# A change to a kernel

A Trainium2 kernel in raw Bass. Each change is traced through the code before it is run; then its result is given, and at the end why.

## The inputs

From the reference program:

~~~python
D_MODEL = 1024
BATCH = 1
SEQ = 512
DEPTH = 2
N_MIXERS = 2
HEAD_DIM = 128
N_MAIN_HEADS = 12
N_MEM_HEADS = 4
N_MEM = 256
INNER = (N_MAIN_HEADS + N_MEM_HEADS) * HEAD_DIM
MAIN_W = N_MAIN_HEADS * HEAD_DIM
MEM_W = N_MEM_HEADS * HEAD_DIM
RET_KEY_DIM = HEAD_DIM // 2
BLOCK_Q = 128
RET_CHUNK = 128
ROPE_BASE = 10000.0
EPS = 1e-6
NEG = -1e30
FOX_IN = 3 * MAIN_W + N_MAIN_HEADS + MEM_W + INNER
RET_IN = 2 * N_MAIN_HEADS * RET_KEY_DIM + MAIN_W + MEM_W + INNER
N_FOX = len(range(0, DEPTH, N_MIXERS))
N_RET = len(range(1, DEPTH, N_MIXERS))
DEPTH_2 = 1
CHUNK = 64
CONV_A_GROUPS = 8
CONV_A_GROUP_DIM = D_MODEL // 16
CONV_A_DIM = CONV_A_GROUPS * CONV_A_GROUP_DIM
CONV_A_WIDTH = 3
DN_HEADS = 4
DN_HEAD_DIM = D_MODEL // 8
DN_DIM = DN_HEADS * DN_HEAD_DIM
DN_CONV_WIDTH = 4
MIX_DIM = CONV_A_DIM + DN_DIM
IN_PROJ_DIM = 3 * CONV_A_DIM + 4 * DN_DIM + 2 * DN_HEADS
N_GROUPS = 4
EXPERTS_PER_GROUP = 8
N_EXPERTS = N_GROUPS * EXPERTS_PER_GROUP
TOP_K = 2
def setup_inputs(seed=0):
    out = dict(first_inputs(seed))
    for name, value in second_inputs(seed + 1).items():
        if name != "x":
            out[name + "_2"] = value
    return out
def setup_inputs(seed=0):
    import zlib
    import numpy as np
    out = dict(_drawn_inputs(seed))
    spreads = {}
    factors = {'mem_norm_g': 6.966}
    for name, (base, spread) in spreads.items():
        noise = np.random.default_rng([zlib.crc32(name.encode()), seed]).standard_normal(out[name].shape)
        drawn = base * np.exp(spread * noise) if base else spread * noise
        out[name] = __import__('jax').numpy.asarray(drawn.astype(out[name].dtype))
    for name, factor in factors.items():
        out[name] = (out[name] * factor).astype(out[name].dtype)
    return out
~~~

## The kernel

This version passes the check below. Parts that the changes do not touch are left out, as marked.

~~~python
import concourse.bass as bass
from concourse import mybir
from contextlib import ExitStack
F32 = mybir.dt.float32
F32R = mybir.dt.float32r
I32 = mybir.dt.int32
ALU = mybir.AluOpType
ACT = mybir.ActivationFunctionType
AX = mybir.AxisListType
P = 128
S = 512
D = 1024
NT = S // P
KD = D // P
# ... lines 15 to 23 left out
C_ID, C_ONE, C_TRI, C_STRI, C_CM, C_CMT, C_PERM, C_BD, C_LVL = [P * n for n in range(9)]
# ... lines 25 to 28 left out
PANEL = 2048
RAW, SPLIT = 2, 3
# ... lines 31 to 33 left out
CAP = 64
NOV = (2 * S - 1) // CAP
NB = NE + NOV + 1
NSLOT = 18
# ... lines 38 to 50 left out
PANELS = panel_order()
PANEL_NO = {ej: n for n, ej in enumerate(PANELS)}
SLOT_USES = [len(range(s, len(PANELS), NSLOT)) for s in range(NSLOT)]
R_W4, R_W8, R_I32, R_J, R_END = 0, 4, 12, 12, 44
def make_schedule():
    panels, steps, units = [], [], []
# ... lines 57 to 159 left out
def program(nc, A, out):
    panels, steps, units = make_schedule()
    NSTEP, NPANEL, NUNIT = len(steps), len(panels), len(units)
# ... lines 163 to 167 left out
    pieces = []
# ... lines 169 to 211 left out
    with ExitStack() as ctx:
# ... lines 213 to 318 left out
        m_a, _ = at("m_a", [P, 6, PANEL], offset=o_aux)
        m_b, _ = at("m_b", [P, 8, PANEL], offset=o_w)
        m_c, _ = at("m_c", [P, 2, PANEL], offset=o_hT + 16384)
        o_m = o_aux + 4 * 6 * PANEL
        m_d, _ = at("m_d", [P, PANEL], offset=o_m)
        m_e, _ = at("m_e", [P, PANEL], offset=o_c + 4 * C_TRI)
# ... lines 325 to 333 left out
        xT, _ = at("xT", [P, 2, KD, P], offset=o_hT + 8192)
        def next_pair(e):
            if e == 1:
                return 1
# ... lines 338 to 346 stand in the diff
        xn_b, _ = at("xn_b", [P, 2, D], offset=o_f)
# ... lines 348 to 356 stand in the diff
        di, _ = at("di", [P, 8], I32, offset=oi + 32)
        ix, _ = at("ix", [P, NB, 2], I32, offset=oi + 64)
# ... lines 359 to 367 left out
        assert o_tg + 64 + 8 * NB + 4 * NE <= oi + 4 * KD * N_END
        OH, _ = at("OH", [P, NT, 2 * P], offset=o_hT + 8192 + 4 * KD * P)
# ... lines 370 to 411 left out
        PJ = [ctx.enter_context(nc.psum_tensor(f"PJ{i}", [P, D], F32)) for i in range(2)]
        PB = [ctx.enter_context(nc.psum_tensor(f"PB{i}", [P, S], F32)) for i in range(4)]
        PS, PT, PO = PB[0:2], PB[2], PB[3]
        def sem(name):
            return ctx.enter_context(nc.semaphore(name))
# ... lines 417 to 425 left out
        lo_done = sem("lo_done")
        mm_done = sem("mm_done")
        freed_act = sem("freed_act")
        freed_dve = sem("freed_dve")
        freed = {"act": freed_act, "dve": freed_dve}
# ... lines 431 to 479 left out
        m_full = [sem(f"m_full{i}") for i in range(NSLOT)]
        hn_st = [sem("hn_st0"), sem("hn_st1")]
        (r_mm, r_g, r_e, r_E, r_rk, r_dst, r_ov, r_tab, r_sc, r_ix, r_i2, r_set) = [
            sem(n) for n in ("r_mm", "r_g", "r_e", "r_E", "r_rk", "r_dst", "r_ov", "r_tab", "r_sc",
                             "r_ix", "r_i2", "r_set")]
        m_mm, x_tr, x_ca, x_cd = [sem(n) for n in ("m_mm", "x_tr", "x_ca", "x_cd")]
        x_g = [sem("x_g0"), sem("x_g1")]
        h_th, h_sl, h_mid, h_tr, h_cp, y_ev = [sem(n) for n in ("h_th", "h_sl", "h_mid", "h_tr", "h_cp", "y_ev")]
        r_oh, r_hc, r_x1, r_xc = sem("r_oh"), sem("r_hc"), sem("r_x1"), sem("r_xc")
# ... lines 489 to 523 left out
        def _(sp):
            sp.dma_start(xn[:], A["mem"].rearrange("(t p) d -> p t d", p=P)).then_inc(s_mem, 16)
            sp.dma_start(cst[:, C_ID:C_ID + P], A["cst"][:, C_ID:C_ID + P]).then_inc(s_id, 16)
            kv_back = [n for n, pn in enumerate(panels) if pn["layer"] == 1][0]
            for n, pn in enumerate(panels):
                if n == kv_back:
                    sp.wait_ge(v_done, 16)
                    sp.wait_ge(s_kv, 16)
                    sp.dma_start(kmT[:], A["scr_kv"][:, 0:NMEM * NM].rearrange("p (a b) -> p a b", a=NMEM)
                                 ).then_inc(s_kv, 16)
                    sp.dma_start(vm[:], A["scr_kv"][:, NMEM * NM:].rearrange("p (a b) -> p a b", a=2)
                                 ).then_inc(s_kv, 16)
                if n == 1:
                    sp.wait_ge(s_mem, 16)
                if n == 2:
                    sp.dma_start(x[:], A["x"].rearrange("(t p) d -> p t d", p=P)).then_inc(s_x, 16)
                if n == 4:
                    sp.dma_start(cst[:, C_ONE:], A["cst"][:, C_ONE:]).then_inc(s_cst, 16)
                    sp.dma_start(wn_raw[:], A["wn"].rearrange("(k p) n -> p k n", p=P)).then_inc(s_const, 16)
                    sp.dma_start(fb, A["rows"].broadcast_to([P, 20])).then_inc(s_const, 16)
                    sp.dma_start(vecs, A["vecs"]).then_inc(s_const, 16)
                    sp.dma_start(rowc, A["rowc"].broadcast_to([P, R_END])).then_inc(s_const, 16)
                if n >= RAW:
                    sp.wait_ge(hi_done, pieces[n - RAW])
                    sp.wait_ge(lo_done, pieces[n - RAW])
                sp.dma_start(w_raw[:, n % RAW, :], A["w_all"][n]).then_inc(raw_full[n % RAW], 16)
            def load_panel(e, j, n, full):
                one = slice(e, e + 1) if isinstance(e, int) else bass.ds(e, 1)
                sp.dma_start(m_slot(n), A["w_moe"][one, j].rearrange("o p n -> p (o n)")).then_inc(full, 16)
            sp.wait_ge(y_fin, 4)
            sp.wait_ge(mm_done, gdn_step)
            for n, (e, j) in enumerate(PANELS):
# ... lines 556 to 567 stand in the diff
            sp.wait_ge(r_ov, 1)
            with sp.register("sp_nov") as r:
                sp.reg_load(r, ov[0:1, NOV:NOV + 1])
                with sp.If(sp.snap(r) > 0):
                    sp.wait_ge(m_mm, len(PANELS))
                    for b in range(NOV):
                        with sp.register(f"sp_e{b}") as re:
                            sp.reg_load(re, ov[0:1, b:b + 1])
                            e = nc.s_assert_within(sp.snap(re), 0, NE - 1)
                            for j in range(6):
                                if b:
                                    sp.wait_ge(m_mm, len(PANELS) + 2 * b - (j < 4))
                                load_panel(e, j, j, m_full[j])
            for t in (1, 2, 3, 0):
                if t:
                    sp.wait_ge(s_x1, 4 + t)
                else:
                    sp.wait_ge(f_out, 1)
                sp.dma_start(out[0, t * P:(t + 1) * P, :], x[:, t, :]).then_inc(s_out, 16)
            sp.wait_ge(s_out, 64)
# ... lines 588 to 592 left out
        def _(pool):
# ... lines 594 to 630 left out
            pool.dma_start(A["scr_tab"].rearrange("(p b) o -> p b o", p=CAP), ix[0:CAP, :, :]).then_inc(r_tab, 16)
            for t in range(NT):
                pool.wait_ge(n_xn, tiles_before[6] + t + 1)
                pool.dma_start(A["scr_h"][t * P:(t + 1) * P, :], xn_t(6, t)).then_inc(hn_st[t % 2], 16)
# ... lines 635 to 637 left out
                pool.indirect_dma_start(A["scr_tab"], bass.IndirectOffsetOnAxis(ap=di[:, n:n + 1], axis=0),
                                        tg[:, n, :], None).then_inc(r_sc, 16)
            pool.wait_ge(r_sc, 128)
# ... lines 641 to 647 stand in the diff
            pool.wait_ge(r_set, 4)
            pool.wait_ge(r_i2, 2)
            def gather(rows, buf, at, done):
                pool.indirect_dma_start(xs[0:rows, buf, :], None, A["scr_h"],
                                        bass.IndirectOffsetOnAxis(ap=at, axis=0),
                                        bounds_check=S - 1, oob_is_err=False).then_inc(done, 16)
            for p in range(2, NPAIR):
# ... lines 655 to 661 stand in the diff
                with pool.If(pool.snap(r) > 0):
                    pool.wait_ge(x_tr, NPAIR)
                    for b in range(NOV):
                        if b:
                            pool.wait_ge(x_tr, NPAIR + b)
                        gather(CAP, 0, ix[0:CAP, NE + b, 0:1], x_g[0])
# ... lines 668 to 672 left out
        def _(act):
# ... lines 674 to 681 left out
            def split_hi(n, j):
                cnt = panels[n]["n"]
                w = PANEL // cnt
                if j == 0:
                    act.wait_ge(raw_full[n % RAW], raw_count[n])
                    if n >= SPLIT:
                        act.wait_ge(mm_done, panel_end(n - SPLIT))
                act.activation(w_hi[:, n % SPLIT, j * w:(j + 1) * w], w_raw[:, n % RAW, j * w:(j + 1) * w],
                               ACT.Copy).then_inc(hi_done, 1)
            def norm_squares(n):
# ... lines 692 to 701 left out
                for t in range(nt):
                    if n == 5:
                        act.wait_ge(s_x1, t + 1)
                    elif n == 4:
                        act.wait_ge(freed_dve, dve_freed_layer[n // 2 - 1] - (NT - 1 - t))
# ... lines 707 to 709 left out
            def norm_hi(n):
                kind, nt = NORMS[n]
                dst = mT_hi if kind == "mem" else hT_hi
                for q in range(2 * nt):
                    t, hf = q // 2, q % 2
                    act.wait_ge(n_tr, 2 * tiles_before[n] + q + 1)
                    act.activation(dst[:, 4 * hf:4 * hf + 4, t * P:(t + 1) * P],
                                   PB[q % 4][:].rearrange("p (a b) -> p a b", a=4), ACT.Copy).then_inc(n_hi, 1)
            def narrow_out(n, w):
                act.wait_ge(nr_mm, n + 1)
                act.activation(nT[0:w, :], PB[1][0:w, :], ACT.Copy).then_inc(nr_sb, 1)
# ... lines 721 to 725 left out
            def forget_out():
                act.wait_ge(f_cum, 1)
                act.activation(negc[:], PB[1][0:NMAIN, :], ACT.Copy, scale=-1.0).then_inc(f_sc, 1)
            def slot(k, layer):
# ... lines 730 to 734 left out
                if in_layer(k - 1, layer) and units[k - 1]["kind"] != "ret":
# ... lines 736 to 739 left out
                    act.activation(pT[:, (k - 1) % 2, 0:un["w"]], PT[:, 0:un["w"]], ACT.Copy).then_inc(t_copied, 1)
# ... lines 741 to 752 left out
            def evacuate(s):
# ... lines 754 to 757 left out
                act.wait_ge(mm_done, s + 1)
                if kind in ("cq", "ck", "cv"):
# ... lines 760 to 764 left out
                    act.activation(sg[:, m % 2, 3:3 + S], pj[:, 0:S], ACT.Copy).then_inc(freed_act, 1)
                    return
                if kind == "ah":
                    if st["half"]:
                        act.wait_ge(q_fin, 9 + c)
                    act.activation(hb[:, c, :], pj[:, 0:S], ACT.Copy).then_inc(freed_act, 1)
                    return
                if kind == "gz":
                    act.wait_ge(freed_dve, z_freed[tz_before[s] - 1])
# ... lines 774 to 776 left out
                if kind == "kmT":
                    m = 2 * st["half"] + c
                    dst = kvS[:, m * NM:(m + 1) * NM] if st["src"] else kmT[:, m, :]
                    act.activation(dst, pj[:, 0:NM], ACT.Copy).then_inc(freed_act, 1)
                    return
                if kind == "vm":
# ... lines 783 to 785 left out
                    act.activation(dst, pj[:, 0:256], ACT.Copy).then_inc(freed_act, 1)
                    if s == last_kv_step:
                        act.wait_ge(freed_act, st["freed"][1])
                        act.dma_start(A["scr_kv"], kvS[:]).then_inc(s_kv, 16)
                    return
                if kind == "z":
                    if tz_before[s]:
                        act.wait_ge(freed_dve, z_freed[tz_before[s] - 1])
# ... lines 794 to 798 left out
                if kind == "q":
                    act.activation(qT[:, g % 2, c, :], pj[:, 0:S], ACT.Copy).then_inc(freed_act, 1)
                elif kind == "k":
                    act.activation(kT[:, g % 2, c, :], pj[:, 0:S], ACT.Copy).then_inc(freed_act, 1)
                elif kind == "v":
                    act.activation(v[:, g % 2, 2 * c:2 * c + 2, :].rearrange("p a b -> p (a b)"), pj[:, 0:S],
                                   ACT.Copy).then_inc(freed_act, 1)
# ... lines 806 to 861 left out
            def delta_net():
# ... lines 863 to 872 left out
                def key_rows(c):
                    act.wait_ge(g_tr, 5 + c)
                    act.activation(kg[:, c, :], PJ[c // 2][:, (c % 2) * S:(c % 2 + 1) * S],
                                   ACT.Copy).then_inc(g_kr, 1)
# ... lines 877 to 884 left out
                for l in range(1, NLVL):
                    if l == 2:
                        act.activation(gbr, gbr, ACT.Exp).then_inc(g_eg, 1)
                    if l < NLVL - 1:
                        act.wait_ge(g_LT, 4)
                        for c in range(4):
                            if l >= 3:
                                act.wait_ge(g_umm, 4 * (l - 2) + c + 1)
                            act.activation(lt_odd(l + 1)[:, c, :].rearrange("p (q w) -> p q w", w=2 << l),
                                           half(LT[:, c, :], l + 1, 1), ACT.Copy).then_inc(g_col, 1)
                        for c in range(4):
                            act.wait_ge(g_tup, 4 * l + c + 1)
                            act.activation(U[:, c, 256:S].rearrange("p (q w) -> p q w", w=2 << l),
                                           half(T_[:, c, :], l + 1, 1), ACT.Copy).then_inc(g_col, 1)
                    for c in range(4):
                        act.wait_ge(g_tt, 4 * l + c + 1)
                        bank = PJ[c // 2][:, (c % 2) * S:(c % 2 + 1) * S]
                        if l < NLVL - 1:
                            act.activation(TT[:, c, 0:256], bank[:, 256:S], ACT.Copy).then_inc(g_T, 1)
                        else:
                            act.activation(TT[:, c, :], bank, ACT.Copy).then_inc(g_T, 1)
                def key_sums(c):
                    act.wait_ge(g_nmm, c + 1)
                    act.activation(nw[:, c, :], PB[c][:], ACT.Copy).then_inc(g_nw, 1)
                key_sums(0)
                key_sums(1)
                for c in range(4):
# ... lines 912 to 914 left out
                    act.activation(ob[:, :, c * P:(c + 1) * P], PJ[1][:, S:2 * S].rearrange("p (h n) -> p h n", h=4),
                                   ACT.Copy).then_inc(g_oe, 1)
# ... lines 917 to 925 left out
            def y_high(h):
                act.wait_ge(y_t, h + 1)
                act.activation(yb_hi[:, h, :], gz[:, h, :], ACT.Copy).then_inc(y_sd, 1)
# ... lines 929 to 942 left out
            def tile_squares(n, t):
                if t == 0:
                    act.wait_ge(n_ms, sums_before[n])
                if n == 1:
                    act.wait_ge(s_x, 16)
                elif n == 5:
                    act.wait_ge(s_x1, t + 1)
                else:
                    act.wait_ge(freed_dve, dve_freed_layer[n // 2 - 1] - (NT - 1 - t))
                link(act.activation(junk_r[:], x[:, t, :], ACT.Square, accum_out=ss[:, t:t + 1]))
                act.activation(sd[:, t:t + 1], ss[:, t:t + 1], ACT.Sqrt, scale=1.0 / D, bias=epst).then_inc(n_sd, 1)
            def self_squares(t):
                act.wait_ge(freed_dve, dve_freed_layer[1] - (NT - 1 - t))
# ... lines 956 to 958 left out
            def tile_hi(n, t):
                dst = rT_hi if n == 6 else hT_hi
                for hf in range(2):
                    act.wait_ge(n_tr, 2 * (tiles_before[n] + t) + hf + 1)
                    act.activation(dst[:, 4 * hf:4 * hf + 4, t * P:(t + 1) * P],
                                   tile_bank(n, t, hf)[:].rearrange("p (a b) -> p a b", a=4),
                                   ACT.Copy).then_inc(n_hi, 1)
            def tile_norm(n):
                tile_squares(n, 0)
                tile_squares(n, 1)
                for t in range(NT):
                    tile_hi(n, t)
                    if t + 2 < NT:
                        tile_squares(n, t + 2)
            for s, st in enumerate(steps):
# ... lines 974 to 1007 left out
                if L == 1 and s >= last_o[1]:
                    c = s - last_o[1]
                    self_squares(c)
                    if c:
                        tile_squares(5, c - 1)
                if L == 0 and s in (0, 1, 3, 5):
                    tile_squares(1, (s + 1) // 2)
                if L == 0 and s in (2, 4, 6, 8):
                    tile_hi(1, s // 2 - 1)
                if s == narrow_step - 3:
                    act.wait_ge(s_const, 64)
                    act.activation(wn_hi[:], wn_raw[:], ACT.Copy).then_inc(s_wn, 1)
# ... lines 1020 to 1023 left out
                if L == 2:
# ... lines 1025 to 1027 left out
                    if s == gdn_step - 3:
                        decay_exp(0)
                        decay_exp(1)
# ... lines 1031 to 1037 stand in the diff
                act.activation(nT[0:36, ts], (PB[1], PJ[0])[t % 2][0:36, ts], ACT.Copy).then_inc(nr_sb, 1)
            for t in range(NT):
                router_logits_out(t)
            act.wait_ge(r_mm, 1)
# ... lines 1042 to 1046 left out
            def x_copy_act(buf, bank=PB[0][:]):
                return act.activation(xT[:, buf, 0:4, :].rearrange("p a b -> p (a b)"), bank, ACT.Copy)
            def tanh_half(i):
                return act.activation(th[:, i, :], PJ[0][:, S * i:S * i + 256], ACT.Tanh, scale=0.5)
            def mT_copy(i):
# ... lines 1052 to 1059 stand in the diff
                act.wait_ge(m_mm, PANEL_NO[e, 5] + 1)
                if e >= 2:
                    act.wait_ge(c_mm, 4 * (e // 2))
                y_copy(e % 2).then_inc(y_ev, 1)
            for e in range(NE + 1):
# ... lines 1065 to 1067 left out
                if e == 1:
                    act.wait_ge(x_tr, 2)
                    x_copy_act(1).then_inc(x_ca, 1)
                if e and e != NE - 1:
                    down_out(e - 1)
                if e < NE:
                    act.wait_ge(m_mm, PANEL_NO[e, 3] + 1)
                    if e >= 2:
                        act.wait_ge(h_mid, e - 1)
                    tanh_half(e % 2).then_inc(h_th, 1)
# ... lines 1078 to 1084 stand in the diff
                    act.wait_ge(x_tr, p + 1)
                    x_copy_act(p % 2).then_inc(x_ca, 1)
            with act.register("act_nov") as r:
                act.reg_load(r, ov[0:1, NOV:NOV + 1])
                with act.If(act.snap(r) > 0):
                    with act.Fori(0, NOV) as b:
                        act.wait_ge(x_tr, b + (NPAIR + 1))
                        x_copy_act(0).then_inc(x_ca, 1)
                        act.wait_ge(m_mm, b * 2 + (len(PANELS) + 1))
# ... lines 1094 to 1096 left out
                        act.wait_ge(m_mm, b * 2 + (len(PANELS) + 2))
# ... lines 1098 to 1101 left out
            for t in range(NT):
                act.wait_ge(c_add, 8 * (NPAIR - 1) + 2 * t + 2)
                link(act.activation(PJ[t % 2][:], x[:, t, :], ACT.Square, accum_out=ss[:, t:t + 1]))
# ... lines 1105 to 1108 left out
            act.activation(x[:, 0, :], xs[:, 1, :], ACT.Copy, scale=rstd[:, 0:1]).then_inc(f_out, 1)
        @block.vector
        def _(dve):
# ... lines 1112 to 1116 left out
            def split_lo(n, j):
                cnt = panels[n]["n"]
                w = PANEL // cnt
                dve.wait_ge(hi_done, (pieces[n - 1] if n else 0) + j + 1)
                dve.tensor_tensor(w_lo[:, n % SPLIT, j * w:(j + 1) * w], w_raw[:, n % RAW, j * w:(j + 1) * w],
                                  w_hi[:, n % SPLIT, j * w:(j + 1) * w].bitcast(F32),
                                  ALU.subtract).then_inc(lo_done, 1)
# ... lines 1124 to 1226 left out
            def split_head(un):
                L, g, h = un["layer"], un["g"], un["h"]
                par = g % 2
                if h == 0 and g >= 2:
                    dve.wait_ge(mm_done, panel_end(o_panel[(L, g - 2)]))
# ... lines 1232 to 1375 left out
            def delta_net():
# ... lines 1377 to 1388 left out
                for l in range(1, NLVL):
# ... lines 1390 to 1395 left out
                    for c in range(4):
# ... lines 1397 to 1402 left out
                        else:
                            dve.tensor_tensor(even_cols(T_[:, c, :], l), even_cols(T_[:, c, :], l),
                                              parity_banks(PJ[c // 2][:], c, l), ALU.add).then_inc(g_tup, 1)
# ... lines 1406 to 1422 left out
                for c in range(4):
# ... lines 1424 to 1427 left out
                    if c < 3:
                        dve.wait_ge(g_smm, c + 1)
                        if c == 0:
                            dve.tensor_copy(SS[:, 1, :], PJ[1][:, 0:S]).then_inc(g_se, 1)
                            decayed_queries(3)
                        else:
# ... lines 1434 to 1436 left out
                            dve.tensor_tensor(new, new, PJ[1][:, 0:S], ALU.add).then_inc(g_se, 1)
# ... lines 1438 to 1460 left out
            def tile_scale(n, t):
# ... lines 1462 to 1476 left out
                dve.scalar_tensor_tensor(xn_t(n, t), x[:, t, :], rstd[:, t:t + 1], gain[:],
# ... lines 1478 to 1485 left out
            def tile_lo(n, t):
                hi, lo = (rT_hi, rT_lo) if n == 6 else (hT_hi, hT_lo)
                for hf in range(2):
                    dve.wait_ge(n_hi, 2 * (tiles_before[n] + t) + hf + 1)
                    dve.tensor_tensor(lo[:, 4 * hf:4 * hf + 4, t * P:(t + 1) * P],
                                      tile_bank(n, t, hf)[:].rearrange("p (a b) -> p a b", a=4),
                                      hi[:, 4 * hf:4 * hf + 4, t * P:(t + 1) * P].bitcast(F32),
                                      ALU.subtract).then_inc(n_lo, 1)
# ... lines 1494 to 1503 stand in the diff
            for s, st in enumerate(steps):
                L = st["layer"]
                if s == 0 or steps[s - 1]["layer"] != L:
                    if L == 1:
                        tile_rest(3)
                    if L == 2:
                        self_scale(3)
                        tile_lo(5, 0)
                        tile_scale(5, 2)
                        tile_lo(5, 1)
                        tile_scale(5, 3)
                        tile_lo(5, 2)
                        tile_lo(5, 3)
# ... lines 1517 to 1606 left out
            dve.wait_ge(r_mm, 1)
# ... lines 1608 to 1636 left out
            def pair_onehot(first):
                for t in range(NT):
                    for i in (first, first + 1):
                        dve.tensor_scalar(OH[:, t, i * CAP:(i + 1) * CAP], toks[:, 0:CAP], F["r01"][:, t, i:i + 1],
                                          F["E"][:, t, i:i + 1], ALU.is_equal, ALU.mult).then_inc(r_oh, 1)
# ... lines 1642 to 1653 left out
            link(dve.tensor_scalar(ovc, cnt, -1.0 - HALF, 1.0 / CAP, ALU.add, ALU.mult))
# ... lines 1655 to 1660 left out
            link(dve.tensor_scalar(qk_, rk, -HALF, 1.0 / CAP, ALU.add, ALU.mult))
            link(dve.tensor_scalar(qk_, qk_, ROUND, -ROUND, ALU.add, ALU.add))
            link(dve.scalar_tensor_tensor(rk, qk_, -float(CAP), rk, ALU.mult, ALU.add))
# ... lines 1664 to 1667 left out
            tt(blk, blk, ek, ALU.add)
            link(dve.scalar_tensor_tensor(tq, rk, float(NB), blk, ALU.mult, ALU.add))
            dve.tensor_copy(di[:], tq).then_inc(r_dst, 1)
# ... lines 1671 to 1677 stand in the diff
            link(dve.tensor_reduce(cx[:, 0:NOV], c7, AX.X, ALU.add))
            link(dve.tensor_scalar(cx[:, 0:NOV], cx[:, 0:NOV], float(NE - 1), None, ALU.min))
            link(dve.tensor_copy(cx[:, NOV:NOV + 1], ovi[:, NE - 1:NE]))
            dve.tensor_copy(ov[:], cx).then_inc(r_ov, 1)
            def hidden_silu(i):
                return dve.scalar_tensor_tensor(sg_[:, i, :], th[:, i, :], 1.0, PJ[0][:, S * i:S * i + 256],
                                                ALU.add, ALU.mult)
            def hidden_mid(i, b):
                gate_ = hg01[:, b:b + 1] if b < 2 else hg[:, b:b + 1]
                return dve.scalar_tensor_tensor(mid[:, i, :], sg_[:, i, :], gate_,
                                                PJ[0][:, S * i + 256:S * i + S], ALU.mult, ALU.mult)
            def slot_rows(i, b):
                dve.tensor_scalar(G[:, i, :], toks[:], ixf[:, b:b + 1], None, ALU.is_equal).then_inc(h_G, 1)
            def y_low(i):
                dve.tensor_tensor(yl[:, i, :], PJ[1][:, S * i:S * i + S], yh[:, i, :].bitcast(F32),
                                  ALU.subtract).then_inc(y_lo, 1)
            def add_tile(n, t, banks):
# ... lines 1695 to 1697 left out
                for c in range(2):
                    xc = x[:, t, c * S:(c + 1) * S]
                    dve.tensor_tensor(xc, xc, banks[c][:], ALU.add).then_inc(c_add, 1)
            def sum_banks(t):
                return PB[0:2] if t % 2 == 0 else PB[2:4]
            def table_out():
                dve.wait_ge(r_ix, 32)
                for par in range(2):
                    rows = slice(par * CAP, par * CAP + CAP)
# ... lines 1707 to 1718 left out
            for e in range(NE + 1):
# ... lines 1720 to 1723 left out
                        add_tile(NPAIR - 2, t, sum_banks(t))
                if e == NE:
                    dve.wait_ge(y_ev, NE)
# ... lines 1727 to 1733 stand in the diff
                    table_out()
                if 0 < e < NE - 1:
                    dve.wait_ge(y_ev, e)
                    y_low((e - 1) % 2)
                dve.wait_ge(h_th, e + 1)
                hidden_silu(e % 2).then_inc(h_sl, 1)
                dve.wait_ge(h_sl, e + 1)
# ... lines 1741 to 1747 stand in the diff
                if e == NE - 1:
                    add_tile(NPAIR - 2, NT - 1, sum_banks(NT - 1))
                    dve.wait_ge(c_mm, 4 * (NPAIR - 1))
# ... lines 1751 to 1755 left out
                if p > 1:
                    dve.wait_ge(x_tr, p + 1)
                    x_copy_dve(p % 2).then_inc(x_cd, 1)
# ... lines 1759 to 1761 left out
            with dve.register("dve_nov") as r:
                dve.reg_load(r, ov[0:1, NOV:NOV + 1])
                with dve.If(dve.snap(r) > 0):
                    with dve.Fori(0, NOV) as b:
# ... lines 1766 to 1774 left out
                        dve.wait_ge(x_tr, b + (NPAIR + 1))
                        x_copy_dve(0).then_inc(x_cd, 1)
# ... lines 1777 to 1802 left out
        def _(pe):
# ... lines 1804 to 1806 left out
            def norm_transpose(n):
                kind, nt = NORMS[n]
                for q in range(2 * nt):
                    t, hf = q // 2, q % 2
# ... lines 1811 to 1847 left out
            def products(s, middle):
# ... lines 1849 to 1851 left out
                if c == 0:
                    pe.wait_ge(lo_done, pieces[n])
                if s >= 2:
                    who, cnt = steps[s - 2]["freed"]
                    pe.wait_ge(freed[who], cnt)
# ... lines 1857 to 2010 left out
            def delta_net():
# ... lines 2012 to 2020 left out
                pe.wait_ge(freed_dve, steps[gdn_step - 1]["freed"][1])
# ... lines 2022 to 2161 left out
            def tile_transpose(n, t):
# ... lines 2163 to 2167 left out
                if n == 5:
                    for hf in range(2):
                        if t or hf:
                            pe.wait_ge(n_lo, 2 * tiles_before[5] + max(2 * t + hf - 2, 0))
                        for a in range(4):
                            k = 4 * hf + a
                            last = pe.transpose(tile_bank(n, t, hf)[:, a * P:(a + 1) * P],
# ... lines 2175 to 2185 stand in the diff
                        last = pe.transpose(tile_bank(n, t, hf)[:, a * P:(a + 1) * P],
                                            xn_t(n, t)[:, k * P:(k + 1) * P], ident)
                    last.then_inc(n_tr, 1)
            def router_logits(t):
                ts = slice(t * P, (t + 1) * P)
                pe.wait_ge(n_lo, 2 * (tiles_before[6] + t + 1))
                for k in range(KD):
                    last = mm3(pe, (PB[1], PJ[0])[t % 2][0:36, ts], (wn_hi[:, k, N_R:N_R + 36], wn_lo[:, k, N_R:N_R + 36]),
                               (rT_hi[:, k, ts], rT_lo[:, k, ts]), k == 0, k == KD - 1)
                last.then_inc(nr_mm, 1)
# ... lines 2196 to 2200 left out
            for s, st in enumerate(steps):
# ... lines 2202 to 2241 left out
                if s >= 1 and steps[s - 1]["kind"] == "rqk":
                    pe.wait_ge(rr_ready, rope_no(s - 1) + 1)
                    pe.matmul(PJ[(s - 1) % 2][:, S:2 * S], cst[:, C_PERM:C_PERM + P],
# ... lines 2245 to 2250 left out
                if L == 2:
                    sums(s - 1)
                    head_roots(s)
                    if s == gdn_step:
                        y_sums()
# ... lines 2256 to 2263 stand in the diff
            router_logits(2)
            router_columns(1)
            router_logits(3)
            router_columns(2)
            router_columns(3).then_inc(r_mm, 1)
# ... lines 2269 to 2282 left out
            def pair_transpose(buf):
                for k in range(KD):
# ... lines 2285 to 2309 left out
            def combine(n, t, banks, experts):
                parts = [(i, y) for i in experts for y in (yh, yl)]
                for m, (i, y) in enumerate(parts):
                    for c in range(2):
                        rows = slice(c * CAP, (c + 1) * CAP)
                        last = pe.matmul(banks[c][:], G[rows, i, t * P:(t + 1) * P], y[rows, i, :],
                                         start=(m == 0), stop=(m == len(parts) - 1))
                last.then_inc(c_mm, 1)
            def pair_combine(p, t):
                if t == 0:
                    pe.wait_ge(y_lo, 2 * p + 2)
                    pe.wait_ge(h_G, 2 * p + 2)
                    pe.wait_ge(x_ca, min(p + 3, NPAIR))
                    pe.wait_ge(x_cd, min(p + 3, NPAIR))
# ... lines 2324 to 2326 left out
                return PB[0:2] if t % 2 == 0 else PB[2:4]
            def panel_ready(n):
                pe.wait_ge(m_full[n % NSLOT], 16 * (n // NSLOT + 1))
# ... lines 2330 to 2336 stand in the diff
                pe.wait_ge(x_cd, p)
                if p >= 3:
                    pe.wait_ge(c_add, 8 * (p - 2))
                pair_transpose(p % 2).then_inc(x_tr, 1)
            F01 = fld["g01"]
# ... lines 2342 to 2362 stand in the diff
                for t in range(NT):
                    last = pe.matmul(PB[2 + c][:], OH[:, t, P:2 * P], xn_t(6, t)[:, c * S:(c + 1) * S],
                                     start=(t == 0), stop=(t == NT - 1))
                last.then_inc(r_x1, 1)
            def gate_up(e, j):
                n = PANEL_NO[e, j]
                panel_ready(n)
                gate_up_panel(j, n, e % 2, e // 2 % 2, e % 2).then_inc(m_mm, 1)
# ... lines 2371 to 2377 left out
            def down(e, j):
# ... lines 2379 to 2382 left out
                        pe.wait_ge(y_lo, e - 1)
                n = PANEL_NO[e, 4 + j]
# ... lines 2385 to 2391 stand in the diff
                    pe.wait_ge(h_mid, e - 1)
                for j in range(3):
                    if j == 2 and e:
# ... lines 2395 to 2401 stand in the diff
                if e:
                    down(e - 1, 0)
# ... lines 2404 to 2420 left out
            with pe.register("pe_nov") as r:
                pe.reg_load(r, ov[0:1, NOV:NOV + 1])
                with pe.If(pe.snap(r) > 0):
                    with pe.Fori(0, NOV) as b:
                        pe.wait_ge(x_g[0], b * 16 + 8 * NPAIR)
                        pe.wait_ge(c_add, b * 8 + 8 * NPAIR)
                        pair_transpose(0).then_inc(x_tr, 1)
                        pe.wait_ge(x_ca, b + (NPAIR + 1))
                        pe.wait_ge(x_cd, b + (NPAIR + 1))
                        pe.wait_ge(h_mid, b + NE)
                        for j in range(4):
                            pe.wait_ge(m_full[j], b * 16 + 16 * (SLOT_USES[j] + 1))
                            last = gate_up_panel(j, j, 0, 0, 0)
                        last.then_inc(m_mm, 1)
# ... lines 2435 to 2440 left out
                        for j in range(2):
                            pe.wait_ge(m_full[4 + j], b * 16 + 16 * (SLOT_USES[4 + j] + 1))
                            last = down_panel(j, 4 + j, 0)
                        last.then_inc(m_mm, 1)
# ... lines 2445 to 2517 left out
~~~

## The check

Each version is built for the chip and then run in the instruction-level simulator with its race detector on. The run must end, and the outputs must be finite and agree with the reference within bounds. A version can fail by a data race, a semaphore race, a deadlock, NaN or inf, wrong values, a read of memory that it has not written, or a refusal by the build. The simulator fills memory that was never written with NaN and refuses most reads of bytes that still belong to an earlier tile.

## Change 1, to the kernel above

~~~diff
--- before.py
+++ after.py
@@ -338,9 +338,13 @@
             return e // 2 + 1 if e >= 2 and e % 2 == 0 and e // 2 + 1 < NPAIR else 0
         def m_slot(n):
             s = n % NSLOT
-            if s < 14:
-                return m_a[:, s, :] if s < 6 else m_b[:, s - 6, :]
-            return m_c[:, s - 14, :] if s < 16 else (m_d, m_e)[s - 16][:]
+            if s < 6:
+                return m_a[:, s, :]
+            if s < 12:
+                return m_b[:, (NPANEL - 3 + (s - 6) // 2) % SPLIT + SPLIT * (s % 2), :]
+            if s in (12, NSLOT - 1):
+                return (m_d if s == 12 else m_e)[:]
+            return m_b[:, s - 7, :] if s < 15 else m_c[:, s - 15, :]
         rb, _ = at("rb", [P, 2048], offset=o_hT)
         rT_hi, _ = at("rT_hi", [P, KD, S], F32R, offset=o_hT + 16384)
         rT_lo, _ = at("rT_lo", [P, KD, S], F32R, offset=o_w + 49152)
@@ -348,9 +352,13 @@
         junk_r, _ = at("junk_r", [P, D], offset=o_s + 8192)
         def xn_t(n, t):
             return xn[:, t % 2, :] if t < 2 or n != 6 else xn_b[:, t - 2, :]
+        def row_bank(q):
+            return PB[2 + q][:, 0:256] if q < 2 else PJ[1][:, (q - 2) * S:(q - 2) * S + 256]
         def tile_bank(n, t, hf):
             if n == 5:
                 return PB[(0, 2, 3)[(2 * t + hf) % 3]]
+            if n == 6 and t == 2:
+                return PJ[1][:, hf * S:(hf + 1) * S]
             return PB[2 + hf if n == 6 else (2 * t + hf) % 4]
         oi = 16512 + 4 * C_END + 4 * NT * D + 4 * D
         ti, _ = at("ti", [P, NT], I32, offset=oi)
@@ -556,12 +564,16 @@
                 if n == 5:
                     sp.wait_ge(mm_done, o2_first + 8)
                 if n == 6:
+                    sp.wait_ge(mm_done, NSTEP - 2 * NT)
+                if n == 8:
+                    sp.wait_ge(mm_done, NSTEP - NT)
+                if n == 10:
                     sp.wait_ge(mm_done, NSTEP)
+                if n == 13:
+                    sp.wait_ge(r_mm, 1)
                 if n == 17:
                     sp.wait_ge(r_rk, 1)
                     sp.wait_ge(r_set, 3)
-                if n == 12:
-                    sp.wait_ge(r_mm, 1)
                 if n >= NSLOT:
                     sp.wait_ge(m_mm, n - NSLOT + 1)
                 load_panel(e, j, n, m_full[n % NSLOT])
@@ -641,7 +653,7 @@
             for par in range(2):
                 pool.dma_start(ix[par * CAP:par * CAP + CAP, :, :],
                                A["scr_tab"].rearrange("(p b) o -> p b o", p=CAP)).then_inc(r_ix, 16)
-            pool.wait_ge(r_x1, 2)
+            pool.wait_ge(r_x1, 5)
             pool.wait_ge(hn_st[0], 16 * NT // 2)
             pool.wait_ge(hn_st[1], 16 * NT // 2)
             pool.memset(xs[:, 0, :], 0.0).then_inc(r_set, 1)
@@ -655,7 +667,7 @@
                 if p >= 3:
                     pool.wait_ge(x_tr, p - 1)
                 gather(P, p % 2, ix2[:, p:p + 1], x_g[p % 2])
-            pool.wait_ge(m_mm, 12 + NSLOT * (SLOT_USES[12] - 1) + 1)
+            pool.wait_ge(m_mm, 13 + NSLOT * (SLOT_USES[13] - 1) + 1)
             pool.dma_start(g_end[:], A["gains"][5:6, :].broadcast_to([P, D])).then_inc(s_gain, 16)
             with pool.register("pool_nov") as r:
                 pool.reg_load(r, ov[0:1, NOV:NOV + 1])
@@ -1031,7 +1043,13 @@
                     if s == gdn_step - 2:
                         decay_exp(2)
                         decay_exp(3)
-            tile_norm(6)
+            tile_squares(6, 0)
+            tile_squares(6, 1)
+            tile_hi(6, 0)
+            tile_squares(6, 2)
+            tile_squares(6, 3)
+            for t in range(1, NT):
+                tile_hi(6, t)
             def router_logits_out(t):
                 ts = slice(t * P, (t + 1) * P)
                 act.wait_ge(nr_mm, 3 + t)
@@ -1052,8 +1070,10 @@
                 return act.activation(mT[:, i, :], PJ[1][:, S * i:S * i + 256], ACT.Copy)
             def y_copy(i):
                 return act.activation(yh[:, i, :], PJ[1][:, S * i:S * i + S], ACT.Copy)
-            act.wait_ge(x_tr, 1)
-            x_copy_act(0, PB[2][:]).then_inc(x_ca, 1)
+            for q in range(3):
+                act.wait_ge(r_x1, q + 1)
+                act.activation(xT[:, 0, 2 * q:2 * q + 2, :].rearrange("p a b -> p (a b)"), row_bank(q),
+                               ACT.Copy).then_inc(r_xc if q < 2 else x_ca, 1)
             act.wait_ge(hn_st[0], 16 * NT // 2)
             act.wait_ge(hn_st[1], 16 * NT // 2)
             def down_out(e):
@@ -1078,7 +1098,7 @@
                 if e == NE - 1:
                     down_out(e - 1)
                 if e == 0:
-                    act.wait_ge(r_x1, 1)
+                    act.wait_ge(r_x1, 4)
                     act.activation(xs[:, 1, 0:S], PB[2][:], ACT.Copy).then_inc(r_xc, 1)
                 p = next_pair(e)
                 if p > 1:
@@ -1494,10 +1514,12 @@
             def tile_stage(n, c):
                 if c >= 1:
                     tile_scale(n, c - 1)
-                if c >= 2:
+                if c == 2 or (c == 3 and n != 6):
                     tile_lo(n, c - 2)
             def tile_rest(n):
                 tile_scale(n, NT - 1)
+                if n == 6:
+                    tile_lo(n, 1)
                 tile_lo(n, 2)
                 tile_lo(n, 3)
             dve.memset(epst, EPS).then_inc(s_set, 1)
@@ -1671,7 +1693,7 @@
             def x_copy_dve(buf, bank=PB[1][:]):
                 return dve.tensor_copy(xT[:, buf, 4:8, :].rearrange("p a b -> p (a b)"), bank)
             dve.wait_ge(x_tr, 1)
-            x_copy_dve(0, PB[3][:]).then_inc(x_cd, 1)
+            dve.tensor_copy(xT[:, 0, 6:8, :].rearrange("p a b -> p (a b)"), row_bank(3)).then_inc(x_cd, 1)
             c7 = cmp7.rearrange("p (j e) -> p j e", j=NOV)
             tt(c7, ovi.unsqueeze(1).broadcast_to([P, NOV, NE]),
                rowc[:, R_J:R_J + NOV].unsqueeze(2).broadcast_to([P, NOV, NE]), ALU.is_le)
@@ -1727,7 +1749,7 @@
                     y_low((NE - 1) % 2)
                     break
                 if e == 1:
-                    dve.wait_ge(r_x1, 2)
+                    dve.wait_ge(r_x1, 5)
                     dve.tensor_copy(xs[:, 1, S:2 * S], PB[3][:]).then_inc(r_xc, 1)
                     dve.wait_ge(x_tr, 2)
                     x_copy_dve(1).then_inc(x_cd, 1)
@@ -1741,7 +1763,7 @@
                 if e >= 2:
                     dve.wait_ge(h_tr, e - 1)
                 if e == 0:
-                    dve.wait_ge(m_mm, 1)
+                    dve.wait_ge(m_mm, PANEL_NO[0, 3] + 1)
                     dve.tensor_scalar(hg01, PB[0][:, 0:2], 0.5, None, ALU.mult).then_inc(r_hc, 1)
                     dve.wait_ge(r_hc, 1)
                 hidden_mid(e % 2, e).then_inc(h_mid, 1)
@@ -2175,11 +2197,13 @@
                                                 xn_t(n, t)[:, k * P:(k + 1) * P], ident)
                         last.then_inc(n_tr, 1)
                     return
-                back = 1 if n == 6 else 2
+                back = 1 if n == 6 and t == 1 else 2
+                if n == 6 and t == 2:
+                    pe.wait_ge(freed_dve, steps[NSTEP - 1]["freed"][1])
                 if n == 1 and t == 0:
                     pe.wait_ge(n_lo, 2 * tiles_before[1])
                 for hf in range(2):
-                    if t >= back:
+                    if t >= back and not (n == 6 and t == 2):
                         pe.wait_ge(n_lo, 2 * (tiles_before[n] + t - back) + hf + 1)
                     for a in range(4):
                         k = 4 * hf + a
@@ -2256,8 +2280,8 @@
                     if s == last_o2 + 2:
                         tile_transpose(6, 0)
             tile_transpose(6, 1)
+            router_logits(0)
             tile_transpose(6, 2)
-            router_logits(0)
             tile_transpose(6, 3)
             router_logits(1)
             router_columns(0)
@@ -2330,7 +2354,7 @@
             def transpose_next(p):
                 if p == 1:
                     pe.wait_ge(r_hc, 1)
-                    pe.wait_ge(r_xc, 2)
+                    pe.wait_ge(r_xc, 4)
                 else:
                     pe.wait_ge(x_g[p % 2], 16 * (p // 2))
                 pe.wait_ge(x_ca, p)
@@ -2342,21 +2366,24 @@
             for t in range(NT):
                 pe.wait_ge(n_xn, tiles_before[6] + t + 1)
             keep_clock(PB[2], 4)
-            def pair_rows(p, banks):
-                for t in range(NT):
-                    pe.wait_ge(r_oh, 2 * t + 2)
-                    for k in range(KD):
-                        last = pe.matmul(banks[k // 4][:, (k % 4) * P:(k % 4 + 1) * P],
-                                         xn_t(6, t)[:, k * P:(k + 1) * P], OH[:, t, p * P:(p + 1) * P],
-                                         start=(t == 0 and k % 4 == 0), stop=(t == NT - 1 and k % 4 == 3))
-                last.then_inc(x_tr, 1)
-            pair_rows(0, (PB[2][:], PB[3][:]))
-            pe.wait_ge(r_oh, 2 * NT + 1)
-            for i in range(2):
-                for t in range(NT):
-                    for c in range(2):
-                        pe.matmul(PB[0][c * CAP:(c + 1) * CAP, i:i + 1], OH[:, t, i * CAP:(i + 1) * CAP],
-                                  F01[:, t, i:i + 1], start=(t == 0), stop=(t == NT - 1))
+            def first_rows(q):
+                for k in range(2 * q, 2 * q + 2):
+                    for t in range(NT):
+                        if k == 0:
+                            pe.wait_ge(r_oh, 2 * t + 2)
+                        last = pe.matmul(row_bank(q)[:, (k % 2) * P:(k % 2 + 1) * P],
+                                         xn_t(6, t)[:, k * P:(k + 1) * P], OH[:, t, 0:P],
+                                         start=(t == 0), stop=(t == NT - 1))
+                last.then_inc(r_x1 if q < 3 else x_tr, 1)
+            def first_gates():
+                pe.wait_ge(r_oh, 2 * NT + 1)
+                for i in range(2):
+                    for t in range(NT):
+                        for c in range(2):
+                            pe.matmul(PB[0][c * CAP:(c + 1) * CAP, i:i + 1], OH[:, t, i * CAP:(i + 1) * CAP],
+                                      F01[:, t, i:i + 1], start=(t == 0), stop=(t == NT - 1))
+            first_rows(0)
+            first_rows(1)
             def second_rows(c):
                 if c == 0:
                     pe.wait_ge(r_oh, 4 * NT)
@@ -2385,7 +2412,7 @@
                 panel_ready(n)
                 down_panel(j, n, e % 2).then_inc(m_mm, 1)
             for e in range(NE):
-                if e % 2 == 0:
+                if e % 2 == 0 and e:
                     pe.wait_ge(x_ca, e // 2 + 1)
                     pe.wait_ge(x_cd, e // 2 + 1)
                 if e >= 2:
@@ -2395,7 +2422,16 @@
                         hidden_turn(e - 1)
                     if j == 2 and e == 1:
                         second_rows(1)
+                    if e == 0 and j < 2:
+                        pe.wait_ge(r_xc, j + 1)
+                    if e == 0 and j == 2:
+                        pe.wait_ge(x_ca, 1)
                     gate_up(e, j)
+                    if e == 0 and j < 2:
+                        first_rows(j + 2)
+                    if e == 0 and j == 2:
+                        first_gates()
+                        pe.wait_ge(x_cd, 1)
                     if e % 2 and e >= 3 and j % 2 == 0:
                         pair_combine((e - 3) // 2, j)
                         pair_combine((e - 3) // 2, j + 1)
~~~

### Trace

1. Hunks in order.
   - `m_slot`: new slot-to-buffer map over m_a, m_b, m_c, m_d, m_e.
   - `row_bank` is added, and `tile_bank` sends tile (6,2) to PJ[1].
   - SP waits: n=6, 8, 10, 13 (`mm_done`, `r_mm`).
   - Pool: `r_x1` 2→5; the gain wait moves from slot 12 to 13.
   - ACT: order of squares and hi for norm 6; three copies into xT buffer 0; `r_x1` 1→4.
   - DVE: `tile_lo(6,1)` moves to `tile_rest`; a quarter copy; `r_x1` 2→5; the `m_mm` wait for hg01.
   - PE: transpose guards, order of `router_logits(0)`, `r_xc` 2→4, `first_rows`/`first_gates` replace `pair_rows`, and new waits in expert 0.

2. Is the slot map one-to-one? Slots 0-5 are m_a. Slots 6..11 give base (NPANEL-3+0,0,1,1,2,2)%3, plus 0 for even and 3 for odd slots, so all of m_b[0..5]. Slot 12 is m_d, 13 and 14 are m_b[6] and m_b[7], 15 and 16 are m_c[0] and m_c[1], 17 is m_e. All 18 are distinct and no index leaves its tile.

3. Are they free when loaded? m_b is 8 panels of 8192 bytes at o_w. rT_lo at `o_w + 49152` is m_b[6:8]. The first six fit w_hi (3) and w_lo (3), in either order; their declarations are left out. Slots 6 and 7 then hold hi and lo of panel NPANEL-3. Two later panels with NT tile steps each end at NSTEP, so `mm_done >= NSTEP - 2*NT` means that panel has been read. Slots 8 and 9 use NSTEP-NT, and 10 and 11 use NSTEP. The existing `o2_first + 8` and the last NT frees being one per tile agree with four steps per panel. No later split rewrites these residues.

4. Slots 13, 14 (rT_lo) and 15, 16 (rT_hi) come after `r_mm` at n=13. m_e stays behind `r_rk`. m_d now loads at n=12 with `mm_done NSTEP` but without `r_mm`. Does router data live at o_m? The declarations at lines 325-333 and the aux map are left out; no printed tile shows an overlap. This stays open.

5. Gain: old slot 12 was m_b[6], and new slot 13 is m_b[13-7]=m_b[6]. With 192 panels SLOT_USES[13]=10, so the wait is 13+162+1=176. Its last panel is 175 and the next would be 193. The count holds.

6. Norm 6, ACT against DVE against PE. ACT: squares 0, 1, hi 0, squares 2, 3, hi 1, 2, 3. DVE: scale 0; scale 1, lo 0; scale 2; scale 3, lo 1, 2, 3. PE: T0 during the steps, then T1, logits 0, T2, T3, logits 1. ACT squares 3 needs the last `freed_dve`, which needs the PE products and what DVE does before it (scale 0; scale 1, lo 0); lo 0 needs hi 0, already earlier on ACT. DVE scale 3 needs squares 3. hi 1 needs T1, and T1 needs lo 0, already earlier on DVE. T2 needs scale 2. T3 needs scale 3 and lo 1, which needs hi 1. There is no cycle. The increments of `n_hi` and `n_lo` keep tile order, so each count names the intended tile.

7. Banks: T1 overwrites PB[2], PB[3] with back=1, waiting for lo(0,hf). T3 has back=2, waiting for 2*(tb+1)+hf+1, the DVE read of tile 1 from the same bank. The ACT read precedes that by `n_hi`. T2 goes to PJ[1] and waits for the final step's `freed_dve`, so whichever parity the last step had, PJ[1] is drained. The DVE is the evacuator of these last steps, as the squares' waits on `dve_freed_layer` show.

8. `router_logits(0)` earlier: it waits for `n_lo` of tile 0 and writes PB[1], a bank no norm-6 transpose uses. ACT reads it later through `nr_mm 3+t`, with the order of logits unchanged. `router_columns` is left out, so whether it writes PJ[1] while tile 2 is read cannot be settled. The later choice of PB[2], PB[3] and PJ[1] avoids PB[0] and PB[1], but proves nothing.

9. `first_rows(q)`: k=2q, 2q+1, each a complete group over t before the next start. The Trainium skill's PSUM page says a `first_mm` clears the bits of the whole bank in its quadrants but not data. The first group is complete when the second starts, so values survive. k=0 walks `r_oh` 2, 4, 6, 8; later k need nothing more.

10. Before first_rows(0), `router_logits(3)` required `n_lo` of tile 3, so PB[2], PB[3] and tile 2's PJ[1] have been read. first_rows(2) and (3) fill PJ[1] banks 0 and 1, separate banks, so ACT reading q=2 does not meet PE writing q=3.

11. Semaphores: `r_x1` gets 1, 2, 3 from q=0..2, then 4 and 5 from `second_rows`. ACT waits 1, 2, 3, then 4; DVE and Pool wait 5. `r_xc`: ACT q0=1, q1=2; ACT's xs copy and DVE's xs copy make 4. Could `r_xc >= 2` be met by the xs copies? They need `r_x1` 4 and 5, from `second_rows`, which PE issues after; its first call is in left-out lines. x_tr becomes 1 from q=3, so later pair counts are unchanged.

12. Expert 0 by hand: wait r_xc 1, panel 0, rows q2; wait r_xc 2, panel 1, rows q3; wait x_ca 1, panel 2, gates, wait x_cd 1, then panel 3. x_ca needs r_x1=3, already issued; x_cd needs x_tr=1, already issued. DVE reaches its copy after the one-hots, including the count 2NT+1 that the gates need. No cycle. Does panel j read only k=2j, 2j+1? `gate_up_panel` is left out; 4 panels × 2048 columns over 8 k give 1024 per k, matching 512 gate and 512 up columns, so two k per panel fits.

13. gate_up(0) accumulates in PJ[0] bank 0 while rows and gates use other banks, so its bits survive. But it no longer waits for x_cd before panel 0: could DVE still read PJ[0] ranks? Logits in PJ[0] were copied by ACT before r_mm; the rank bank is left out. PJ[1] for q=2 raises the same unseen point.

14. hg01: first_gates precedes gate_up(0,3) on PE. The tensor page says matmuls complete in order, so `m_mm >= PANEL_NO[0,3]+1` covers the gates; the old value 1 would not. PB[0] reuse keeps `r_hc`.

15. second_rows(0) over PB[2] follows r_xc 1, and (1) over PB[3] follows r_xc 2. PJ[1] reuse for hidden transposes follows x_ca 1 and x_cd 1. OH starts 4096 bytes above xT buffer 0, so early copies miss it. The copies are [P,256] to [P,256], and both engines may read PSUM.

16. Weighing: every printed count and bank closes. The riskiest new access is the tile-2 and row use of PJ[1], closed by `pe.wait_ge(freed_dve, steps[NSTEP - 1]["freed"][1])` and the `n_lo` wait of `router_logits(3)`. What remains is unseen: m_d before `r_mm`, and the ranking banks. A pass is forecast, with a data race as the alternative.

Verdict before the run: it passes the check (chance of passing: 77 in 100).

### Result

The version passed the check. It also gave the right result on a Trainium2 chip.

## Why change 1 passed

A near version failed with a data race:

~~~text
RaceCondition: Single-core race (core 0)
READ(w_lo_58) without proper synchronization with prior op WRITE(m_b_118) that updates m_full6 to 16, but this READ only waited on m_full6 >= 0. The prior op is SDMA packets on HWDGE queue of SP (qSPDynamicHW) engines 0,1,2,3,4,5,6,7,8,9,10,11,12,13,14,15 (#108 on engine 0).
Prior Instruction I-445 :  SP DMACopy wait:S[lo_done]>=224 out=[dt.float32@m_b_118_set+8192:[[16384, 128], [1, 2048]]] in=[dt.float32@in_w_moe_set+2097152:[[2048, 128], [1, 2048]]] queue=qSPDynamicHW mode=Copy oob_is_err=True cce_op=AluOpType.bypass single_packet=False ant_dge_precooked=True  update:S[m_full6]+=16
[cut]
~~~

From that version to this one:

~~~diff
--- before.py
+++ after.py
@@ -342,6 +342,5 @@
                 return m_a[:, s, :]
             if s < 12:
-                a = (NPANEL - 2) % SPLIT
-                return m_b[:, (4, 5, a, 2 + a, 1 - a, 3 - a)[s - 6], :]
+                return m_b[:, (NPANEL - 3 + (s - 6) // 2) % SPLIT + SPLIT * (s % 2), :]
             if s in (12, NSLOT - 1):
                 return (m_d if s == 12 else m_e)[:]
@@ -566,5 +565,5 @@
                     sp.wait_ge(mm_done, o2_first + 8)
                 if n == 6:
-                    sp.wait_ge(lo_done, pieces[NPANEL - 1])
+                    sp.wait_ge(mm_done, NSTEP - 2 * NT)
                 if n == 8:
                     sp.wait_ge(mm_done, NSTEP - NT)
~~~

The tightest place is the early loading of expert panels over `w_hi` and `w_lo` while the last products still read them. A DMA may overwrite a split buffer only after the matmuls reading it have completed.

The message fixes the layout: the write goes to `m_b_118_set+8192`, and 8192 / 2048 = 4, so it is `m_b[4]`. Its reader is `w_lo`, likely residue 1. The near version sent slot 6 there after `lo_done` reached 224, printed as `lo_done, pieces[NPANEL - 1]`. That count says the last panel has been split, not multiplied. Splitting panel n waits for `panel_end(n - SPLIT)`, not for the products of panel n itself, so the last panel can still be unread.

The passing version picks the residue of panel NPANEL-3 for slots 6 and 7 and waits for `mm_done, NSTEP - 2 * NT`, which is NSTEP-8. With four steps in each of the last two panels, that is the end of panel NPANEL-3. Slots 8 and 9 take the next residue at NSTEP-4, slots 10 and 11 the last at NSTEP. No later panel is split into them. The rule comes from the code; the tensor page adds that matmuls complete in program order, so the count proves the reads done. The map and the wait changed together, and no run shows either alone.

The trace in hindsight. The forecast was right. Step 3 decided it: it paired each residue with its `mm_done` bound and noted that no later split rewrites them. Step 16 ranked the `PJ[1]` use as riskiest, while the near version broke at the place step 3 had closed.

Steps 3, 4, 8, 12 and 13 leaned on left-out lines: the split layout and steps per panel, the router data near `m_d`, `router_columns`, `gate_up_panel`, and the ranking bank. The message supports the layout by placing `w_lo` under `m_b[4]`. The pass leaves no failure at `m_d` before `r_mm` or at the ranking banks in the simulated order, and the chip run gave right values.

To carry over. When loads are moved earlier onto a rotating operand buffer, match each target index to the panel it last held and wait on the counter of the matmuls that read it; a count that shows only that this panel has been filled in says nothing about those reads.
